# Forward pass of a four-stage, adaptively modulated sequence network

A Trainium2 kernel in Tile, and a series of changes to it. Each change is traced through the code, then its result is given.

The kernel runs four stages, listed in `L0` to `L3`, on a 256-token sequence held in `X` as eight 128-feature columns, with two context sequences beside it. Weight pieces stream from `wp` through the tag `w` of `w_p`; each is split into a float32r `hi` and a remainder `lo`, and `mm3` adds three products in PSUM. After the first shift and scale, which the start phase computes, modulation vectors come chunk by chunk from the generator `mod_groups`, which takes one piece of `mp` per chunk and works either on the PE with `S` or `S2`, or on DVE in `x_vector` with a replicated row of `crows`. The step lists fix the order in which work is traced, the start phase runs under `tc.manual_schedule` for PE, DVE and Activation, and Tile adds the semaphores and the slot waits.

## The inputs

The reference program's inputs, by name, type and shape:

~~~text
x: float32 [1, 256, 1024]
c: float32 [1, 1024]
ctx: float32 [1, 256, 1024]
c_ctx: float32 [1024]
norm_g: float32 [2, 1024]
mod_w: float32 [2, 1024, 3072]
mod_b: float32 [2, 3072]
ev_w_in: float32 [1, 1024, 5120]
ev_conv_w: float32 [1, 31, 1024]
ev_conv_b: float32 [1, 1024]
ev_ln_g: float32 [1, 1024]
ev_ln_b: float32 [1, 1024]
ev_sconv_w: float32 [1, 4, 1024]
ev_sconv_b: float32 [1, 1024]
ev_w_r: float32 [1, 2, 8, 128, 128]
ev_b_r: float32 [1, 2, 1024]
ev_w_i: float32 [1, 2, 8, 128, 128]
ev_b_i: float32 [1, 2, 1024]
ev_lam: float32 [1, 2, 1024]
ev_w_out: float32 [1, 2048, 1024]
od_w_in: float32 [1, 1024, 4096]
od_w_grp: float32 [1, 4, 512, 512]
od_scale: float32 [1, 2048]
od_w_out: float32 [1, 2048, 1024]
final_g: float32 [1024]
c_2: float32 [1, 1024]
ctx_2: float32 [1, 256, 1024]
c_ctx_2: float32 [1024]
w_mod_2: float32 [1, 1024, 6144]
b_mod_2: float32 [1, 6144]
g_mix_2: float32 [1, 1024]
g_ffn_2: float32 [1, 1024]
w_in_2: float32 [1, 1024, 5632]
lb_gamma_2: float32 [2, 2, 512]
g_norm_a_2: float32 [1, 128]
ln_v_g_2: float32 [1, 512]
ln_v_b_2: float32 [1, 512]
w_s_2: float32 [1, 4, 128, 128]
b_s_2: float32 [1, 4, 128]
w_pa_2: float32 [1, 512, 1024]
w_pb_2: float32 [1, 512, 1024]
w_o_2: float32 [1, 1024, 1024]
w_up_2: float32 [1, 1024, 5632]
w_down_2: float32 [1, 2816, 1024]
g_final_2: float32 [1024]
~~~

## The kernel

This version passes the check below. Parts that the changes do not touch are left out, as marked.

~~~python
from contextlib import ExitStack
import numpy as np
import concourse.bass as bass
import concourse.tile as tile
from concourse import mybir
F32 = mybir.dt.float32
F32R = mybir.dt.float32r
I32 = mybir.dt.int32
AF = mybir.ActivationFunctionType
ALU = mybir.AluOpType
PSUM = bass.MemoryType.PSUM
LR = 4
LS = 2
NW = 11
MB = (6, 0)
MLATE = 0
TAIL = 400
LSB = 3
FENCE0 = -1
NT2 = 8
EARLY = (1, 1)
NT4 = 11
NUP = 3
CV = [7, 8, 7, 8, 8, 5, 7, 8]
FENCE = -1
DIRECT = ('gv', 'so')
HOLD = ((), (), ())
LATE = [0, 2000, 600, 0]
SW = 512
SW_FROM = 0
START = [('w', 17), ('l', 4), ('x', 0), ('a', 0), ('y', 0), ('k', 0), ('w', 1), ('q', 0), ('w', 4), ('s', 0), ('f', 0), ('z', 0), ('r', 0), ('S', 0), ('a', 1), ('l', 2), ('k', 1), ('Z', 0), ('q', 1), ('f', 1), ('R', 0), ('a', 2), ('l', 2), ('r', 1), ('k', 2), ('q', 2), ('f', 2), ('s', 1), ('z', 1), ('R', 1), ('a', 3), ('l', 2), ('r', 2), ('k', 3), ('S', 1), ('Z', 1), ('q', 3), ('f', 3), ('R', 2), ('a', 4), ('l', 2), ('r', 3), ('k', 4), ('q', 4), ('f', 4), ('s', 2), ('z', 2), ('R', 3), ('a', 5), ('l', 2), ('r', 4), ('k', 5), ('S', 2), ('Z', 2), ('q', 5), ('f', 5), ('R', 4), ('a', 6), ('l', 2), ('r', 5), ('k', 6), ('q', 6), ('f', 6), ('s', 3), ('z', 3), ('R', 5), ('a', 7), ('l', 0), ('r', 6), ('k', 7), ('S', 3), ('Z', 3), ('q', 7), ('f', 7), ('R', 6), ('r', 7), ('R', 7), ('n', 1)]
L0 = [
    ('c', 0), ('glu', 5), ('cv', 3), ('sh', 5), ('d', 0), ('md', 1), ('cv', 5), ('ml', 1), ('glu', 4), ('md', 1),
    ('xb', 0), ('md', 1), ('md', 1), ('glu', 7), ('sh', 4), ('glu', 6), ('gb', 0), ('cv', 4), ('ml', 1), ('xb', 1),
    ('sh', 6), ('ml', 1), ('sh', 7), ('gb', 1), ('cv', 7), ('cv', 6), ('xb', 2), ('rb', 0), ('ml', 1), ('ln', 0),
    ('rb', 1), ('gb', 2), ('lb', 0), ('md', 1), ('xb', 3), ('md', 1), ('rb', 2), ('md', 1), ('gb', 3), ('ga', 1), ('ga', 0),
    ('ml', 1), ('co', 0), ('ml', 1), ('ml', 1), ('rb', 3), ('ml', 1), ('co', 1), ('ga', 2), ('co', 2), ('ra', 0),
    ('ga', 3), ('co', 3), ('ra', 2), ('ra', 1), ('ra', 3),
]
FIRST = [(), (('sh', 0),), (('sh', 1), ('cv', 0)), (('sh', 2), ('cv', 1), ('sh', 3), ('cv', 2))]
L1 = [
    ('u', 0, 0), ('u', 0, 1), ('ml', 1, 0), ('md', 1, 0), ('u', 1, 0), ('gate', 0, 0), ('gate', 1, 0), ('md', 1, 0),
    ('gate', 0, 1), ('grp', 0, 0), ('gate', 1, 1), ('row', 0, 0), ('u', 2, 0), ('u', 1, 1), ('gate', 2, 0),
    ('ml', 1, 0), ('u', 2, 1), ('grp', 1, 0), ('gate', 2, 1), ('row', 1, 1), ('row', 1, 0), ('grp', 2, 0),
# ... lines 45 to 47 left out
L2 = [
    ('vc', 1), ('vc', 0), ('f', 0), ('vt', 1), ('q', 1), ('md', 1), ('md', 1), ('f', 1), ('f', 2), ('md', 1), ('vt', 0),
    ('md', 1), ('md', 1), ('q', 0), ('f', 3), ('so', 0), ('ctx', 0), ('chunk', 0), ('gu', 0),
    ('intra', 0), ('intra', 1), ('gv', 0), ('ctx', 1), ('gv', 1), ('md', 1), ('inter', 0), ('inter', 1),
    ('chunk', 1), ('gu', 1), ('inter', 2), ('fn', 'gu'), ('inter', 4), ('so', 1), ('intra', 3), ('fn', 'gv'),
    ('ga', 0), ('md', 1), ('intra', 2), ('ml', 1), ('sgu', 0), ('inter', 3), ('ga', 1), ('ml', 1), ('ml', 1),
    ('inter', 5), ('inter', 6), ('gb', 0), ('gb', 2), ('ga', 2), ('inter', 7), ('ga', 3), ('ml', 1), ('oa', 0),
    ('gb', 3), ('fn', 'so'), ('gb', 1),
]
L2B = [('p', 0), ('p', 1), ('row', 0), ('p', 2), ('md', 1), ('p', 3), ('row', 1), ('row', 2), ('ml', 1), ('row', 3)]
L3 = [
    ('up', 0), ('up', 1), ('up', 2), ('up', 3), ('up', 4), ('down', 0), ('down', 1), ('up', 5), ('md', 1), ('up', 6),
    ('down', 2), ('up', 7), ('md', 1), ('up', 12), ('md', 1), ('up', 8), ('up', 9), ('up', 10), ('down', 3),
    ('md', 1), ('down', 4), ('up', 11), ('md', 1), ('down', 5), ('up', 20), ('up', 14), ('up', 13), ('up', 15),
    ('up', 16), ('up', 17), ('up', 18), ('down', 8), ('down', 6), ('down', 7), ('up', 19), ('up', 21), ('down', 9),
    ('down', 10),
]
ON_DVE = ('gate1', 'gate2', 'shift3', 'scale3', 'gate3')
LOADS = [('r', 0, 0), ('m', 1, 0), ('r', 0, 1), ('m', 2, 0), ('m', 3, 0), ('r', 1, 0), ('r', 1, 1), ('m', 4, 0), ('r', 2, 0), ('m', 5, 0), ('r', 2, 1), ('m', 6, 0), ('r', 3, 0), ('m', 7, 0), ('r', 3, 1), ('c', 0, 0)]
P = 128
D = 1024
KT = 8
T = 256
NF = 22
H = 4
TD = 12
GS = (0, 1)
VEC = [
    ("c", 8), ("c_ctx", 8), ("c_2", 8), ("c_ctx_2", 8), ("norm_g", 16), ("mod_b", 48),
    ("ev_conv_w", 256), ("taps", 8 * TD), ("ev_conv_b", 8), ("ev_ln_g", 8), ("ev_ln_b", 8), ("ev_sconv_w", 32),
    ("ev_sconv_b", 8), ("ev_b_r", 16), ("ev_b_i", 16), ("ev_lam", 16), ("od_scale", 16),
    ("final_g", 8), ("b_mod_2", 48), ("g_mix_2", 8), ("g_ffn_2", 8), ("lb_gamma_2", 16),
    ("g_norm_a_2", 1), ("g_final_2", 8),
]
VOFF = {}
# ... lines 83 to 86 left out
NV = _o
C_ID, C_SEL, C_SEL2, C_SEL4, C_MOD, C_CNT, C_MF, C_MB, C_RF = 0, 128, 136, 138, 142, 174, 430, 558, 686
NC = 942
def constants():
    a = np.zeros((P, NC), np.float32)
    a[:, C_ID:C_ID + P] = np.eye(P)
    for j in range(4):
        for i in range(2):
            a[32 * j + i, C_SEL + 2 * j + i] = 1.0
            a[32 * j + i, C_SEL2 + i] = 1.0
            a[32 * j + i, C_SEL4 + 2 * (j % 2) + i] = 1.0
    a[:, C_MOD:C_MOD + 32] = np.arange(P)[:, None] // 4 == np.arange(32)
    t = np.arange(64)
    for g, w in enumerate((2, 4, 8, 16)):
        cnt = np.minimum(t + w // 2, 64) - np.maximum(t - w // 2, 0)
        a[:, C_CNT + 64 * g:C_CNT + 64 * (g + 1)] = 1.0 / cnt
    s = np.arange(P)[:, None]
    u = np.arange(P)[None, :]
    same = (s // 64) == (u // 64)
    a[:, C_MF:C_MF + P] = same & (s <= u)
    a[:, C_MB:C_MB + P] = same & (s >= u)
    q = np.arange(T) % 64
    a[:, C_RF:C_RF + T] = q != 0
    return a
def pack(inp):
    def cols(w, lo, hi):
        return w[:, lo:hi]
    def piece_k8(*parts):
        ws = [p.reshape(KT, P, -1) for p in parts]
        return np.concatenate(ws, axis=2).transpose(1, 0, 2).reshape(P, 2048)
    def piece_rows(w):
        return w.reshape(2, P, D).transpose(1, 0, 2).reshape(P, 2048)
    wp = []
    ev = inp["ev_w_in"][0]
    for r, g in ((0, 0), (0, 1), (1, 0), (1, 1)):
        w = ev[512 * r:512 * (r + 1)]
        w = np.concatenate([w[:, 256 * g:256 * (g + 1)], w[:, D + 256 * g:D + 256 * (g + 1)]], axis=1)
        wp.append(w.reshape(4, P, 512).transpose(1, 0, 2).reshape(P, 2048))
    wr, wi = inp["ev_w_r"][0], inp["ev_w_i"][0]
    gates = np.stack([wr[0], wi[0], wr[1], wi[1]], axis=1).transpose(2, 0, 1, 3).reshape(P, 4, 1024).transpose(1, 0, 2)
    wo = inp["ev_w_out"][0]
    part = {
# ... lines 129 to 140 left out
    part = {
        "u": lambda g, j: piece_k8(od[:, 512 * g + 256 * j:512 * g + 256 * (j + 1)]),
        "gate": lambda g, j: piece_k8(od[:, 2048 + 512 * g + 256 * j:2048 + 512 * g + 256 * (j + 1)]),
        "grp": lambda g, j: inp["od_w_grp"][0][g].reshape(4, P, 512).transpose(1, 0, 2).reshape(P, 2048),
        "row": lambda g, j: piece_rows(oo[512 * g + 256 * j:512 * g + 256 * (j + 1)]),
    }
# ... lines 147 to 159 left out
    for name, m in L2B:
        if name == "p":
            ws = [w[:, 256 * m:256 * (m + 1)].reshape(4, P, 256) for w in (pa, pb)]
            wp.append(np.concatenate(ws, axis=0).transpose(1, 0, 2).reshape(P, 2048))
        elif name == "row":
            wp.append(piece_rows(w_o[256 * m:256 * (m + 1)]))
    up, dn = inp["w_up_2"][0], inp["w_down_2"][0]
    F = NF * P
    for name, m in L3:
        if name == "up":
            wp.append(piece_k8(up[:, 128 * m:128 * (m + 1)], up[:, F + 128 * m:F + 128 * (m + 1)]))
        elif name == "down":
            wp.append(piece_rows(dn[256 * m:256 * (m + 1)]))
    wp = np.stack(wp)
    mw, mw2 = inp["mod_w"], inp["w_mod_2"][0]
    m0, m1 = mw[0], mw[1]
    first = np.stack([np.concatenate([m0[:, P * k:P * (k + 1)], m0[:, D + P * k:D + P * (k + 1)]], axis=1)
                      for k in range(8)]).reshape(8, KT, P, 256).transpose(0, 2, 1, 3)
    full = lambda *w: np.concatenate(w, axis=1).reshape(8, P, 2048)
    half = lambda w: w.reshape(4, 2, P, D).transpose(0, 2, 1, 3).reshape(4, P, 2048)
    blk = lambda w, i: w[:, D * i:D * (i + 1)]
    mp = np.concatenate([first.reshape(8, P, 2048), full(blk(m0, 2), blk(m1, 0)), half(blk(m1, 1)),
                         half(blk(mw2, 0)), half(blk(mw2, 1)), half(blk(m1, 2).T), *(half(blk(mw2, i).T) for i in range(2, 6))])
    taps = np.concatenate([inp["ev_conv_w"][0], np.zeros((1, D), np.float32)]).reshape(8, 4, 8, 4, 32)
    taps = taps.transpose(4, 1, 2, 0, 3).reshape(P, 256)
    given = {**inp, "ev_conv_w": taps.T, "taps": inp["ev_conv_w"][0][:TD]}
    vec = np.concatenate([np.asarray(given[n]).reshape(-1, P) for n, _ in VEC], axis=0).T
    act = [np.asarray(inp[n][0]).T.reshape(KT, P, T).transpose(1, 0, 2) for n in ("x", "ctx", "ctx_2")]
    rep = lambda a: np.broadcast_to(np.asarray(a).reshape(1, 512), (P, 512))
    tok = np.concatenate([inp["w_s_2"][0].transpose(2, 0, 1).reshape(P, 512), rep(inp["b_s_2"]),
                          rep(inp["ln_v_g_2"]), rep(inp["ln_v_b_2"])], axis=1)
    arr = {"gates": gates, "wp": wp, "mp": mp, "vec": vec, "xT": act[0], "cT": act[1], "c2T": act[2], "tok": tok,
           "cst": constants(), "crow": np.stack([np.asarray(inp[n]).reshape(D) for n in ("c", "c_2")])}
    return {k: np.ascontiguousarray(v) for k, v in arr.items()}
def build(tc, gates, wp, mp, vec, xT, cT, c2T, tok, cst, crow, out, dbg=None):
    nc = tc.nc
    dbg = dbg or {}
    ctx = ExitStack()
    pool = lambda name, bufs=1, **kw: ctx.enter_context(tc.tile_pool(name=name, bufs=bufs, **kw))
    def tap(name, ap):
        if name in dbg:
            nc.sync.dma_start(dbg[name], ap)
# ... lines 202 to 205 left out
    def t4(name, shape=(P, 4, T), dt=F32):
        return wk.tile(list(shape), dt, name=name, tag="t4", bufs=NT4)
    def t2(name, shape=(P, 512), dt=F32):
        return wk.tile(list(shape), dt, name=name, tag="t2", bufs=NT2)
    def t1(name, shape=(P, T), dt=F32):
        return wk.tile(list(shape), dt, name=name, tag="t1", bufs=5)
    def pair(name, dt=F32):
        return [t4(f"{name}{i}", dt=dt) for i in range(2)]
    HH = con.tile([P, 2, 2, KT, T + 2], F32R, name="hh")
    def h_parts(seq, full=False):
        return [HH[:, i, seq, :, :] if full else HH[:, i, seq, :, 0:T] for i in range(2)]
    def bank(tag, bufs):
        return psum.tile([P, 512], F32, tag=tag, bufs=bufs, name=tag)
# ... lines 219 to 221 left out
    V = con.tile([P, NV], F32, name="V")
    nc.sync.dma_start(V, vec)
    X = con.tile([P, KT, T], F32, name="X")
    nc.sync.dma_start(X, xT)
    C = con.tile([P, C_CNT], F32, name="C")
    def v(name, i=0, n=1):
        o, _ = VOFF[name]
        return V[:, o + i:o + i + n]
# ... lines 230 to 233 left out
    ones = con.tile([P, P], F32, name="ones")
    nc.vector.memset(ones, 1.0)
    eps6 = con.tile([P, 1], F32, name="eps6")
    nc.vector.memset(eps6, 1e-6)
    eps12 = con.tile([P, 1], F32, name="eps12")
    nc.vector.memset(eps12, 1e-12)
    mhalf = con.tile([P, 2], F32, name="mhalf")
    nc.vector.memset(mhalf, -0.5)
    tables, fence = {}, []
    def order_after(i, before):
        tc.add_manual_dep(i, before.name, mybir.DependencyInfo(mybir.DependencyClass.NoSync, mybir.DependencyReason.DATA),
                          reason="engine order")
    def act(out, in_, func, **kw):
        i = nc.scalar.activation(out, in_, func, **kw).ins
        if "last" in tables:
            order_after(i, tables["last"])
        tables["last"] = i
        return i
    def table(name):
        i = nc.scalar.preload_act_table_set(name).ins
        if "last" in tables:
            order_after(i, tables["last"])
        tables["last"] = i
    def flat(ap):
        return ap.rearrange("p a t -> p (a t)")
    def split(hi, lo, src):
        a = nc.scalar.copy(hi, src).ins
        return a, nc.vector.tensor_tensor(out=lo, in0=src, in1=hi.bitcast(F32), op=ALU.subtract).ins
    npieces = wp.shape[0]
    raws, pieces, taken = [], [], [0]
    def halves(raw, width):
        hi, lo = (w_p.tile([P, 2048], F32R, name="w") for i in range(2))
        for c in range(0, 2048, width):
            c = slice(c, c + width)
            ops = split(hi[:, c], lo[:, c], raw[:, c])
            tables["split"] = ops[0]
            if fence:
                for a, b in zip(ops, fence[-1]):
                    order_after(a, b)
        return hi, lo
    def load_ahead(n_raw, n_split):
        while len(raws) < min(npieces, taken[0] + n_raw):
            r = w_p.tile([P, 2048], F32, name="w")
            nc.sync.dma_start(r, wp[len(raws)])
            raws.append(r)
        while len(pieces) < min(npieces, taken[0] + n_split):
            i = len(pieces)
            pieces.append(halves(raws[i], SW if i > SW_FROM else 2048))
            raws[i] = None
    def start_piece():
        r = w_p.tile([P, 2048], F32, name="w")
        raws.append(None)
        pieces.append(None)
        taken[0] += 1
        return r, wp[taken[0] - 1]
    def piece(last=False):
        load_ahead(LR, LSB if last else LS)
        taken[0] += 1
        p = pieces[taken[0] - 1]
        pieces[taken[0] - 1] = None
        return p
    def cut(pc, **kw):
        (k, n), = kw.items()
        return [w.rearrange(f"p ({k} m) -> p {k} m", **kw) for w in pc]
    def mm3(o, wh, wl, xh, xl, start, stop):
        nc.tensor.matmul(o, wh, xh, start=start, stop=False)
        nc.tensor.matmul(o, wh, xl, start=False, stop=False)
        nc.tensor.matmul(o, wl, xh, start=False, stop=stop)
    def mm_w(o, w, x, at, start, stop):
        if len(w) == 1:
            nc.tensor.matmul(o, w[0][at], x[0], start=start, stop=stop)
        else:
            mm3(o, w[0][at], w[1][at], x[0], x[1], start, stop)
    def mm_cols(o, w, j, h):
        for k in range(KT):
            mm_w(o, w, [x(k) if callable(x) else x[:, k, :] for x in h], np.s_[:, k, 128 * j:128 * (j + 1)], k == 0, k == KT - 1)
    def cols_both(o, w, j):
        for k in range(KT):
            mm_w(o, w, [HH[:, i, :, k, 0:T] for i in range(2)], np.s_[:, k, 128 * j:128 * (j + 1)], k == 0, k == KT - 1)
    def cols_split(pc, name):
        w = cut(pc, k=KT)
        o = []
        for j in range(2):
            b = mm_bank()
            c = np.s_[128 * j:128 * (j + 1)]
            for k in range(KT):
                nc.tensor.matmul(b, w[0][:, k, c], HH[:, :, 0, k, 0:T], start=k == 0, stop=False)
                nc.tensor.matmul(b[:, 0:T], w[1][:, k, c], HH[:, 0, 0, k, 0:T], start=False, stop=k == KT - 1)
            o.append(t1(name))
            nc.scalar.copy(o[j], b[:, T:512])
            nc.vector.tensor_tensor(out=o[j], in0=o[j], in1=b[:, 0:T], op=ALU.add)
        return o
    def cols2(pc, h):
        b = mm_bank()
        w = cut(pc, k=KT)
        for j in range(2):
            mm_cols(b[:, T * j:T * (j + 1)], w, j, h)
        return b
    def toks(o, w, h, s):
        for k in range(KT):
            a, b = h[0][:, k, 128 * s:128 * (s + 1)], h[1][:, k, 128 * s:128 * (s + 1)]
            nc.tensor.matmul(o, a, w[0][:, k, :], start=k == 0, stop=False)
            nc.tensor.matmul(o, a, w[1][:, k, :], start=False, stop=False)
            nc.tensor.matmul(o, b, w[0][:, k, :], start=False, stop=k == KT - 1)
    def mm_rows(banks, pc, x, first, last):
        w = cut(pc, k=2)
        for m in range(8):
            o = banks[m // 2][:, T * (m % 2):T * (m % 2 + 1)]
            for k in range(2):
                mm_w(o, w, x(k), np.s_[:, k, 128 * m:128 * (m + 1)],
                     first and k == 0 and m % 2 == 0, last and k == 1 and m % 2 == 1)
    def acc_of(acc, m):
        return acc[m // 2][:, T * (m % 2):T * (m % 2 + 1)]
    def small(name, n=2):
        return con.tile([P, n], F32, name=name, tag="small", bufs=4)
    def spread(col):
        dg = t1("dg", (P, 2, P))
        nc.vector.tensor_scalar(out=dg[:, 0, :], in0=ident, scalar1=col[:, 0:1], scalar2=None, op0=ALU.mult)
        nc.scalar.activation(dg[:, 1, :], ident, AF.Copy, scale=col[:, 1:2])
        b = ms_bank()
        for i in range(2):
            nc.tensor.matmul(b[:, 128 * i:128 * (i + 1)], ones, dg[:, i, :], start=i == 0, stop=i == 1)
        return b[:, 0:T]
    def rstd_of(ms, n, eps):
        c = small("rs")
        nc.vector.tensor_scalar(out=c, in0=ms, scalar1=1.0 / n, scalar2=eps, op0=ALU.mult, op1=ALU.add)
        nc.gpsimd.tensor_tensor(c, c, mhalf, ALU.pow)
        return spread(c)
    S = con.tile([P, KT, 32], F32, name="S")
    S2 = con.tile([P, KT, 32], F32, name="S2")
    nc.gpsimd.memset(S, 0.0)
    nc.gpsimd.memset(S2, 0.0)
    for s, a, b in ((S, "c", "c_ctx"), (S2, "c_2", "c_ctx_2")):
        act(s[:, :, 0], v(a, 0, 8), AF.Silu)
        act(s[:, :, 1], v(b, 0, 8), AF.Silu)
    warm_bank = [None]
    def warm(n):
        for i in range(n):
            nc.tensor.matmul(warm_bank[0][:, 0:P], ones, ones, start=True, stop=True)
    start_pm = {}
    def mod_load(k, load):
        w = w_p.tile([P, KT, 256], F32, name="w")
        load(w, mp[k].rearrange("p (k m) -> p k m", k=KT))
        start_pm[k] = w
    def mod_part(k):
        w, b = start_pm[k], ms_bank()
        for i in range(2):
            for j in range(4):
                nc.tensor.matmul(b[32 * j:32 * (j + 1), 0:256], S[:, 4 * i + j, :], w[:, 4 * i + j, :], start=i == 0, stop=i == 1)
        start_pm[k] = b
    def mod_row(k):
        b = start_pm[k]
        start_pm[k] = b, t1("row")
        nc.scalar.copy(start_pm[k][1], b[:, 0:256])
    def mod_start(k):
        b, row = start_pm.pop(k)
        pv = b[:, 256:260]
        for i in range(2):
            nc.tensor.matmul(pv[:, 2 * i:2 * (i + 1)], row[:, 128 * i:128 * (i + 1)], sel2, start=True, stop=True)
        two = lambda a: a.to_broadcast([P, 2])
        nc.vector.scalar_tensor_tensor(out=A0[:, k, :], in0=pv[:, 2:4], scalar=v("norm_g", k), in1=two(b1[:, k:k + 1]),
                                       op0=ALU.mult, op1=ALU.add)
        start_pm[k] = pv
    def mod_shift(k):
        nc.vector.tensor_scalar(out=S0[:, k, :], in0=start_pm.pop(k)[:, 0:2], scalar1=v("mod_b", k), scalar2=None, op0=ALU.add)
    md = {}
    def x_vector(block, c, w):
        name, s, bias = block
        if c == 0:
            md[name] = con.tile([P, 8, 1], F32, name=name)
        o = md[name]
        for i in range(2):
            nc.vector.scalar_tensor_tensor(out=w[:, i, :], in0=w[:, i, :], scalar=1.0, in1=s, op0=ALU.mult, op1=ALU.mult,
                                           accum_out=o[:, 2 * c + i, :])
        if c == 3:
            nc.vector.tensor_tensor(out=o[:, :, 0], in0=o[:, :, 0], in1=bias, op=ALU.add)
    crows = [con.tile([P, D], F32, name=f"crow{i}") for i in range(2)]
    def cond_rows():
        for i, r in enumerate(crows):
            c = crow[i:i + 1, :]
            nc.sync.dma_start(r, bass.AP(c.tensor, c.offset, [[0, P], [1, D]]))
            act(r, r, AF.Silu)
    def mod_groups():
        at = 8
        late = yield
        for blocks in ((("gate0", S, v("mod_b", 16, 8)), ("shift1", S, v("mod_b", 24, 8))), (("scale1", S, v("mod_b", 32, 8)),),
                       (("shift2", S2, v("b_mod_2", 0, 8)),), (("scale2", S2, v("b_mod_2", 8, 8)),),
                       (("gate1", crows[0], v("mod_b", 40, 8)),), (("gate2", crows[1], v("b_mod_2", 16, 8)),),
                       (("shift3", crows[1], v("b_mod_2", 24, 8)),), (("scale3", crows[1], v("b_mod_2", 32, 8)),),
                       (("gate3", crows[1], v("b_mod_2", 40, 8)),)):
            nb = len(blocks)
            chunks = 4 * nb
            pm = None
            for c in range(chunks):
                w = w_p.tile([P, 2048], F32, name="w")
                nc.sync.dma_start(w, mp[at])
                at += 1
                here = tc.cur_priority
                tc.cur_priority += late
                if blocks[0][0] in ON_DVE:
                    x_vector(blocks[0], c, w.rearrange("p (k m) -> p k m", k=2))
                    tc.cur_priority = here
                    late = yield
                    continue
                if c == 0:
                    pm = ms_bank()
                for j in range(4):
                    k, s = (c, blocks[j // 2][1]) if nb == 2 else (2 * c + j // 2, blocks[0][1])
                    nc.tensor.matmul(pm[32 * j:32 * (j + 1), :], s[:, k, :], w[:, 512 * j:512 * (j + 1)],
                                     start=c == 0, stop=c == chunks - 1)
                if c == chunks - 1:
                    row = t2("row")
                    nc.scalar.copy(row, pm)
                    pt = ms_bank()
                    n = 4 * nb
                    for b in range(4):
                        nc.tensor.matmul(pt[:, n * b:n * (b + 1)], row[:, 128 * b:128 * (b + 1)], sel if nb == 2 else sel4,
                                         start=True, stop=True)
                    pv = pt[:, 0:4 * n].rearrange("p (b h j i) -> p h b j i", b=4, h=nb, i=2)
                    tc.cur_priority = here + TAIL
                    for h, (name, _, bias) in enumerate(blocks):
                        o = con.tile([P, 8, 2], F32, name=name)
                        for i in range(2):
                            nc.vector.tensor_tensor(out=o[:, :, i].rearrange("p (j b) -> p b j", b=4), in0=pv[:, h, :, :, i],
                                                    in1=bias.rearrange("p (j b) -> p b j", b=4), op=ALU.add)
                        md[name] = o
                tc.cur_priority = here
                late = yield
    mods = mod_groups()
    next(mods)
    def mod_chunks(n, late=0):
        for _ in range(n):
            try:
                mods.send(late)
            except StopIteration:
                return
    def mod_vector(name):
        while name not in md:
            mod_chunks(1)
        return md[name]
    def scale_g(name, g, sc, i):
        a = con.tile([P, 8], F32, name=name)
        nc.vector.scalar_tensor_tensor(out=a, in0=sc[:, :, i], scalar=1.0, in1=g, op0=ALU.add, op1=ALU.mult)
        return a
    def shift_of(name, sc, i):
        a = con.tile([P, 8], F32, name=name)
        nc.vector.tensor_copy(a, sc[:, :, i])
        return a
    def modulate_k(k, xk, rs, a, sh, h):
        t = t1("xa")
        nc.vector.scalar_tensor_tensor(out=t, in0=xk, scalar=a, in1=rs, op0=ALU.mult, op1=ALU.mult)
        a = nc.scalar.activation(h[0][:, k, :], t, AF.Identity, bias=sh).ins
        b = nc.vector.scalar_tensor_tensor(out=h[1][:, k, :], in0=t, scalar=sh, in1=h[0][:, k, :].bitcast(F32),
                                           op0=ALU.add, op1=ALU.subtract).ins
        return a, b
    def modulate(x_ap, rs, a, sh, h):
        for k in range(KT):
            ops = modulate_k(k, x_ap(k), rs, a[:, k:k + 1], sh[:, k:k + 1], h)
            if k == FENCE:
                fence.append(ops)
    def token_sums(sums):
        ms = ms_bank()
        for i in range(2):
            nc.tensor.matmul(ms[:, i:i + 1], sums[:, 128 * i:128 * (i + 1)], ones[:, 0:1], start=i == 0, stop=i == 1)
        return ms
    def sumsq_all(xs):
        sq = pair("xsq")
        sums = sq[0][:, 2, :]
        for i in range(2):
            nc.scalar.activation(sq[i], xs[i], AF.Square)
        for i in range(2):
            nc.vector.tensor_tensor(out=sq[i][:, 0:2, :], in0=sq[i][:, 0:2, :], in1=sq[i][:, 2:4, :], op=ALU.add)
        nc.vector.tensor_tensor(out=sq[0][:, 0:2, :], in0=sq[0][:, 0:2, :], in1=sq[1][:, 0:2, :], op=ALU.add)
        nc.vector.tensor_tensor(out=sums, in0=sq[0][:, 0, :], in1=sq[0][:, 1, :], op=ALU.add)
        return token_sums(sums)
    def shift_columns(h, sh):
        two = lambda a: a[:, :, None].to_broadcast([P, KT, 2])
        nc.vector.tensor_copy(h[0][:, :, T:T + 2], two(sh))
        nc.vector.tensor_tensor(out=h[1][:, :, T:T + 2], in0=two(sh), in1=h[0][:, :, T:T + 2].bitcast(F32), op=ALU.subtract)
    def cols_early(pc, h, rs):
        w = cut(pc, k=KT)
# ... lines 515 to 521 left out
        for b in banks:
            t, c = t1("t"), small("c", 1)
            nc.scalar.copy(c, b[:, T:T + 1])
            nc.vector.tensor_tensor(out=t, in0=b[:, 0:T], in1=rs, op=ALU.mult)
            out.append((t, c))
        return out
    def residual(acc, gate, weight=None, hold=(), early=None):
        ms = ms_bank()
        o = ms[:, 0:T]
        for m in range(8):
            pairs = m < 6
            with tc.high_priority():
                tables["sum"] = nc.vector.scalar_tensor_tensor(out=X[:, m, :], in0=acc_of(acc, m), scalar=gate[:, m:m + 1],
                                                               in1=X[:, m, :], op0=ALU.mult, op1=ALU.add).ins
                if pairs and m % 2 == 0:
                    continue
# ... lines 538 to 547 left out
                else:
                    s1 = t1("s1")
                    kw = {} if weight is None else {"scale": weight[:, m:m + 1]}
                    tables["square"] = nc.scalar.activation(s1, X[:, m, :], AF.Square, **kw).ins
            for s in ([s1[:, 0, :], s1[:, 1, :]] if m == 5 else [s1]):
                nc.tensor.matmul(o, ones, s, start=m == 1, stop=m == 7)
        if early:
            a, h = early
            for m in range(8):
                nc.scalar.activation(h[0][:, m, 0:T], X[:, m, :], AF.Copy, scale=a[:, m:m + 1])
                nc.vector.scalar_tensor_tensor(out=h[1][:, m, 0:T], in0=X[:, m, :], scalar=a[:, m:m + 1],
                                               in1=h[0][:, m, 0:T].bitcast(F32), op0=ALU.mult, op1=ALU.subtract)
        if hold:
            b = mm_bank()
# ... lines 562 to 564 left out
    def plain_sums():
        sums = []
        for i in range(4):
            sq, s1 = t2("sq2", (P, 2, T)), t1("s1")
            nc.scalar.activation(sq, X[:, 2 * i:2 * i + 2, :], AF.Square)
            nc.vector.tensor_tensor(out=s1, in0=sq[:, 0, :], in1=sq[:, 1, :], op=ALU.add)
            if i % 2:
                nc.vector.tensor_tensor(out=s1, in0=s1, in1=sums.pop(), op=ALU.add)
            sums.append(s1)
        ms = ms_bank()
        for i in range(2):
            nc.tensor.matmul(ms[:, 0:T], ones, sums[i], start=i == 0, stop=i == 1)
        return ms
    def rstd_wide(ms, bias):
        r = t1("rs")
        act(r, ms[:, 0:T], AF.Ln, scale=1.0 / D, bias=bias)
        act(r, r, AF.Exp, scale=-0.5)
        return r
    lbm, om, omn, e0, e1 = (con.tile([P, 8], F32, name=n) for n in ("lbm", "om", "omn", "e0", "e1"))
    with ExitStack() as st0:
        lp = st0.enter_context(tc.tile_pool(name="l0", bufs=1))
        ct = pair("ct")
        ctk = lambda k: ct[k // 4][:, k % 4, :]
        b1 = con.tile([P, 8], F32, name="b1")
        nc.vector.scalar_tensor_tensor(out=b1, in0=v("mod_b", 8, 8), scalar=1.0, in1=v("norm_g", 0, 8), op0=ALU.add, op1=ALU.mult)
        A0 = con.tile([P, 8, 2], F32, name="A0")
        S0 = con.tile([P, 8, 2], F32, name="S0")
# ... lines 592 to 602 left out
        def norm_sums():
            norm["ms"] = ms_bank()
            for i in range(4):
                nc.tensor.matmul(norm["ms"][:, 0:T], ones, sq[i // 2][:, i % 2, :], start=i == 0, stop=i == 3)
        pcs = {}
        in_order = []
        def load(out, in_):
            i = nc.sync.dma_start(out, in_).ins
            if in_order:
                order_after(i, in_order[-1])
            in_order.append(i)
        def rows_in(s, g):
            if s % 2 == 0:
                pcs["raw", g] = start_piece()
                pcs[s // 2, g] = [pcs["raw", g][0]]
            raw, src = pcs["raw", g]
            c = slice(1024 * (s % 2), 1024 * (s % 2) + 1024)
            load(raw[:, c], src[:, c])
        def context_in(i, j):
            for i in range(2):
                load(ct[i], cT[:, 4 * i:4 * i + 4, :])
        def context():
            rs = rstd_of(norm["ctx"][:, 0:2], D, 1e-6)
            for k in range(KT):
                modulate_k(k, ctk(k), rs, A0[:, k, 1:2], S0[:, k, 1:2], hc)
        def features(k):
            t = t1("xa")
            nc.vector.scalar_tensor_tensor(out=t, in0=X[:, k, :], scalar=A0[:, k, 0:1], in1=rsx, op0=ALU.mult, op1=ALU.mult)
            mod_shift(k)
            nc.scalar.activation(hx[0][:, k, :], t, AF.Identity, bias=S0[:, k, 0:1])
            tables["low"] = nc.vector.scalar_tensor_tensor(out=hx[1][:, k, :], in0=t, scalar=S0[:, k, 0:1],
                                                           in1=hx[0][:, k, :].bitcast(F32), op0=ALU.add, op1=ALU.subtract).ins
        def half_piece(s, g, low):
            if s % 2 == 0 and not low:
                pcs[s // 2, g] += [w_p.tile([P, 2048], F32R, name="w") for i in range(2)]
            raw, hi, lo = pcs[s // 2, g]
            width = 512 if (s, g) == (0, 0) else 1024
            for c in range(1024 * (s % 2), 1024 * (s % 2) + 1024, width):
                c = slice(c, c + width)
                if low:
                    tables["low"] = nc.vector.tensor_tensor(out=lo[:, c], in0=raw[:, c], in1=hi[:, c].bitcast(F32),
                                                            op=ALU.subtract).ins
                else:
                    nc.scalar.copy(hi[:, c], raw[:, c])
        def rows(k, g):
            w = cut(pcs[k // 4, g][1:], k=4)
            for wp_, hp in ((0, 0), (0, 1), (1, 0)):
                for i in range(4):
                    nc.tensor.matmul(acc_of(acc[g], i), w[wp_][:, k % 4, 128 * i:128 * (i + 1)], hx[hp][:, k, :],
                                     start=k == 0 and i % 2 == 0 and wp_ + hp == 0, stop=k == KT - 1 and i % 2 == 1 and wp_ == 1)
        loads = iter(LOADS)
        with tc.manual_schedule(engines={mybir.EngineType.PE, mybir.EngineType.DVE, mybir.EngineType.Activation}):
            for step, s in START:
                if step == "l":
                    for _ in range(s):
                        what, i, j = next(loads)
                        {"r": rows_in, "m": lambda k, _: mod_load(k, load), "c": context_in}[what](i, j)
                elif step == "a":
                    mod_part(s)
# ... lines 662 to 665 left out
                elif step == "n":
                    load_ahead(LR, s)
                    tables["last"] = tables["split"]
                elif step == "y":
                    rsx = rstd_wide(norm["ms"], eps6)
# ... lines 671 to 687 left out
        sp = con.tile([P, 16], F32, name="sp")
        spn = con.tile([P, 16], F32, name="spn")
# ... lines 690 to 708 left out
        nc.vector.tensor_tensor(out=om, in0=g0, in1=g1, op=ALU.max)
        nc.vector.tensor_tensor(out=e0, in0=g0, in1=om, op=ALU.subtract)
        nc.vector.tensor_tensor(out=e1, in0=g1, in1=om, op=ALU.subtract)
        act(e0, e0, AF.Exp)
        act(e1, e1, AF.Exp)
# ... lines 714 to 722 left out
        UW = 284 - U0
        ups = [lp.tile([P, 287], F32, name=f"up{i}") for i in range(NUP)]
# ... lines 725 to 727 left out
        def parts(src):
            r = t2("yh", dt=F32R), t2("yl", dt=F32R)
            split(*r, src)
            return [a.rearrange("p (k t) -> p k t", k=2) for a in r]
        def glu(m, a, g):
            sg = t1("sg")
            first = act(sg, g, AF.Tanh, scale=0.5)
            up = up_of[m] = ups[len(up_of) % NUP]
            last = nc.vector.scalar_tensor_tensor(out=up[:, 15:15 + T], in0=sg, scalar=1.0, in1=a, op0=ALU.add, op1=ALU.mult)
            return first, last.ins
        def shift(m):
            up = up_of[m]
            four = fours[m] = lp.tile([P, 4, UW], F32, name="four", tag="four", bufs=2)
            for i in range(4):
                u = up[32 * i:32 * (i + 1), U0:U0 + UW]
                nc.sync.dma_start(four[:, i, :], bass.AP(u.tensor, u.offset, [list(u.ap[0]), [1, 4], [1, UW]]))
        def conv(m):
# ... lines 745 to 747 left out
            order_after(nc.vector.tensor_tensor(out=dg.rearrange("p j i f -> p (j i) f"), in0=cmod[:, None, :].to_broadcast([P, 4 * n, 32]),
                                                in1=v("ev_conv_w", 32 * m + 4 * n0, 4 * n)[:, :, None].to_broadcast([P, 4 * n, 32]),
                                                op=ALU.mult).ins, tables["low"])
            b = side_bank()
            for j in range(n):
# ... lines 753 to 765 left out
        def side_bank():
            return mm_bank() if rows_begun else acc_bank()
# ... lines 768 to 773 left out
        def glu_piece(m):
            b = cols2(piece(), hx)
            glu(m, b[:, 0:T], b[:, T:512])
# ... lines 777 to 871 left out
        def conv_root(va):
            rsl = t1("rsl")
            nc.scalar.copy(rsl, rstd_of(va[:, 0:2], D, 1e-5))
            return rsl
        gas, conv_y = {}, {}
        def ga_piece(m):
            gas[m] = t2("sa", (P, 2, T))
            act(flat(gas[m]), cols2(piece(), hx), AF.Silu)
        def conv_out(m, rsl):
            ln = t2("ln", (P, 2, T))
            nc.vector.tensor_tensor(out=ln, in0=cv[m // 2][:, 2 * (m % 2):2 * (m % 2) + 2, :],
                                    in1=rsl[:, None, :].to_broadcast([P, 2, T]), op=ALU.mult)
            for q in range(2):
                k = 2 * m + q
                act(ln[:, q, :], ln[:, q, :], AF.Silu, scale=v("ev_ln_g", k), bias=v("ev_ln_b", k))
            nc.vector.tensor_tensor(out=ln, in0=ln, in1=gas[m], op=ALU.mult)
            return parts(flat(ln))
# ... lines 889 to 929 left out
    with ExitStack() as st1:
        lp = st1.enter_context(tc.tile_pool(name="l1", bufs=1))
# ... lines 932 to 935 left out
        PW = 79
        cnts = lp.tile([P, C_MF - C_CNT], F32, name="cnts")
        nc.gpsimd.dma_start(cnts, cst[:, C_CNT:C_MF])
        bp = [lp.tile([P, 8, PW], F32, name=f"bp{i}") for i in range(2)]
# ... lines 940 to 944 left out
        def pool_in(g, j):
# ... lines 946 to 956 left out
            for lev in range(g + 1):
# ... lines 958 to 960 left out
                dst = lp.tile([P, 8, PW], F32, name="bx", tag=f"bx{lev % 2}")
# ... lines 962 to 969 left out
        def pool_gate(g, j):
            if j == 0:
                sg_[g] = t4("sg1")
            if first[0]:
                for i, (t, c) in enumerate(cols_early(piece(), first.pop(), rs1)):
                    act(sg_[g][:, 2 * j + i, :], t, AF.Silu, bias=c)
                first.append(None)
            else:
                act(flat(sg_[g][:, 2 * j:2 * j + 2, :]), cols2(piece(), hx), AF.Silu)
# ... lines 979 to 995 left out
        def pool_rows(g, j):
            zh, zl = z_[g]
            if not acc:
                acc.extend(acc_bank() for i in range(4))
            rows[0] += 1
            mm_rows(acc, piece(rows[0] == 8), lambda k: (zh[:, 2 * j + k, :], zl[:, 2 * j + k, :]), rows[0] == 1, rows[0] == 8)
        def second_context():
            c2 = pair("c2")
            for i in range(2):
                nc.gpsimd.dma_start(c2[i], c2T[:, 4 * i:4 * i + 4, :])
            c2k = lambda k: c2[k // 4][:, k % 4, :]
            ms = sumsq_all(c2)
            rsc = rstd_of(ms[:, 0:2], D, 1e-6)
            ac2 = scale_g("ac2", v("g_mix_2", 0, 8), mod_vector("scale2"), 1)
            hc = h_parts(1)
            modulate(c2k, rsc, ac2, shift_of("sc2", mod_vector("shift2"), 1), hc)
            return hc
# ... lines 1013 to 1027 left out
        fg2 = con.tile([P, KT], F32, name="fg2")
        half = con.tile([P, KT], F32, name="half")
# ... lines 1030 to 1047 left out
    with ExitStack() as st2:
        lp = st2.enter_context(tc.tile_pool(name="l2", bufs=1))
        tk = lp.tile([P, 2048], F32, name="tk")
        nc.gpsimd.dma_start(tk, tok)
        masks = lp.tile([P, NC - C_MF], F32, name="masks")
# ... lines 1053 to 1055 left out
        def values(m, dst, h):
            if m not in held:
                held[m] = cut(piece(), k=KT)
            b = mm_bank()
            for s in range(2):
                toks(b[:, T * s:T * (s + 1)], held[m], h, s)
            nc.scalar.copy(dst[:, :, T * m:T * (m + 1)], b.rearrange("p (a t) -> p a t", a=2))
# ... lines 1063 to 1073 left out
        def forget_log(d, which):
            kk, ll = hg[d][2:4] if which else hg[d][0:2]
            if not lnexp:
                table("natural_log_exp_and_others")
                lnexp.append(1)
            for h in range(H):
                i = 4 * d + h
                act(ll[:, h, :], kk[:, h, :], AF.Ln, scale=om[:, i:i + 1], bias=lbm[:, i:i + 1])
                nc.vector.tensor_scalar(out=kk[:, h, :], in0=kk[:, h, :], scalar1=omn[:, i:i + 1],
                                        scalar2=om[:, i:i + 1], op0=ALU.mult, op1=ALU.add)
        def transposed(src, name):
            r = []
            for s in range(2):
                tb = ms_bank()
                for h in range(H):
                    nc.tensor.transpose(tb[:, 128 * h:128 * (h + 1)], src[:, h, 128 * s:128 * (s + 1)], ident)
                r.append(t2(name))
                nc.scalar.copy(r[s], tb)
            return r
# ... lines 1093 to 1114 left out
        def chunk_in(d):
# ... lines 1116 to 1122 left out
            mid = con.tile([P, 16, 1], F32, name="mid", tag="mid")
            nc.vector.tensor_scalar(out=mid, in0=bl, scalar1=0.5, scalar2=None, op0=ALU.mult)
            dec = con.tile([P, 16], F32, name="dec", tag="dec", bufs=2)
            act(dec, bl[:, :, 0], AF.Exp)
            em = con.tile([P, 16, 1], F32, name="em", tag="em")
# ... lines 1128 to 1173 left out
        def gate_raw(name, m):
            if name in ("so", "gu") and "hch" not in raw2:
                raw2["hch"] = w_p.tile([P, 2, 4, T], F32, name="w")
# ... lines 1177 to 1201 left out
        def gate_fn(name):
            if name not in DIRECT:
                act(flat(raw2[name]), flat(raw2[name]), fns[name])
# ... lines 1205 to 1219 left out
        def sgu():
            gv, gu = raw2["gv"], raw2["gu"]
            for n in range(2):
                g = gv[:, n, :]
                bs = con.tile([P, 6], F32, name="bs", tag="bs")
                bm = con.tile([P, 2], F32, name="bm", tag="bm")
                rv = con.tile([P, 1], F32, name="rv", tag="rv")
# ... lines 1227 to 1282 left out
        gate2 = con.tile([P, 8], F32, name="gate2h")
# ... lines 1284 to 1335 left out
def kernel(**inputs):
# ... lines 1337 to 1343 left out
    for name, a in arrays.items():
        feed[f"in_{name}"] = a
        args[name] = nc.dram_tensor(f"in_{name}", a.shape, mybir.dt.from_np(a.dtype), kind="ExternalInput").ap()
    args["out"] = nc.dram_tensor("out_0", (P, KT, T), F32, kind="ExternalOutput").ap()
# ... lines 1348 to 1353 left out
~~~

## The check

Each version is built for the chip and then run in the instruction-level simulator with its race detector on. The run must end, and the outputs must be finite and agree with the reference within bounds. A version can fail by a data race (a PSUM bank conflict among them), a semaphore race, a deadlock, NaN or inf, wrong values, a read of memory that it has not written, or a refusal by the build. The simulator fills memory that was never written with NaN and refuses most reads of bytes that still belong to an earlier tile. Tile gives a tile its slot at its first write; tiles of one tag take their slots in the order in which the code first writes them, while other ready work may be reordered; a deadlock over slots is found when the kernel is built.

## Change 1, to the kernel above

~~~diff
--- before.py
+++ after.py
@@ -62,7 +62,7 @@
     ('up', 16), ('up', 17), ('up', 18), ('down', 8), ('down', 6), ('down', 7), ('up', 19), ('up', 21), ('down', 9),
     ('down', 10),
 ]
-ON_DVE = ('gate1', 'gate2', 'shift3', 'scale3', 'gate3')
+ON_DVE = ('scale1', 'gate0', 'gate1', 'gate2', 'shift3', 'scale3', 'gate3')
 LOADS = [('r', 0, 0), ('m', 1, 0), ('r', 0, 1), ('m', 2, 0), ('m', 3, 0), ('r', 1, 0), ('r', 1, 1), ('m', 4, 0), ('r', 2, 0), ('m', 5, 0), ('r', 2, 1), ('m', 6, 0), ('r', 3, 0), ('m', 7, 0), ('r', 3, 1), ('c', 0, 0)]
 P = 128
 D = 1024
@@ -175,11 +175,10 @@
     m0, m1 = mw[0], mw[1]
     first = np.stack([np.concatenate([m0[:, P * k:P * (k + 1)], m0[:, D + P * k:D + P * (k + 1)]], axis=1)
                       for k in range(8)]).reshape(8, KT, P, 256).transpose(0, 2, 1, 3)
-    full = lambda *w: np.concatenate(w, axis=1).reshape(8, P, 2048)
     half = lambda w: w.reshape(4, 2, P, D).transpose(0, 2, 1, 3).reshape(4, P, 2048)
     blk = lambda w, i: w[:, D * i:D * (i + 1)]
-    mp = np.concatenate([first.reshape(8, P, 2048), full(blk(m0, 2), blk(m1, 0)), half(blk(m1, 1)),
-                         half(blk(mw2, 0)), half(blk(mw2, 1)), half(blk(m1, 2).T), *(half(blk(mw2, i).T) for i in range(2, 6))])
+    mp = np.concatenate([first.reshape(8, P, 2048), half(blk(m1, 0)), half(blk(mw2, 0)), half(blk(m1, 1).T),
+                         half(blk(m0, 2).T), half(blk(mw2, 1)), half(blk(m1, 2).T), *(half(blk(mw2, i).T) for i in range(2, 6))])
     taps = np.concatenate([inp["ev_conv_w"][0], np.zeros((1, D), np.float32)]).reshape(8, 4, 8, 4, 32)
     taps = taps.transpose(4, 1, 2, 0, 3).reshape(P, 256)
     given = {**inp, "ev_conv_w": taps.T, "taps": inp["ev_conv_w"][0][:TD]}
@@ -416,8 +415,8 @@
     def mod_groups():
         at = 8
         late = yield
-        for blocks in ((("gate0", S, v("mod_b", 16, 8)), ("shift1", S, v("mod_b", 24, 8))), (("scale1", S, v("mod_b", 32, 8)),),
-                       (("shift2", S2, v("b_mod_2", 0, 8)),), (("scale2", S2, v("b_mod_2", 8, 8)),),
+        for blocks in ((("shift1", S, v("mod_b", 24, 8)),), (("shift2", S2, v("b_mod_2", 0, 8)),),
+                       (("scale1", crows[0], v("mod_b", 32, 8)),), (("gate0", crows[0], v("mod_b", 16, 8)),), (("scale2", S2, v("b_mod_2", 8, 8)),),
                        (("gate1", crows[0], v("mod_b", 40, 8)),), (("gate2", crows[1], v("b_mod_2", 16, 8)),),
                        (("shift3", crows[1], v("b_mod_2", 24, 8)),), (("scale3", crows[1], v("b_mod_2", 32, 8)),),
                        (("gate3", crows[1], v("b_mod_2", 40, 8)),)):
~~~

The change computes `scale1` and `gate0` through `x_vector` with `crows[0]`, loads `shift1` alone, and reorders the modulation blocks together with `mp`. Two things are to be checked: whether `mod_vector` returns `md["scale1"]` and `md["gate0"]` only once all four chunks and the bias add are traced, and whether the packed order and layout of `mp` match the blocks in `mod_groups`.

`x_vector` enters the tile in the table at its first chunk: under `if c == 0:` stands `md[name] = con.tile([P, 8, 1], F32, name=name)`. Each chunk writes columns `2 * c` and `2 * c + 1`, and the bias is added at `c == 3`. `mod_vector` pulls chunks only `while name not in md`, so chunk 0 already ends its loop.

Every block now takes four chunks, which makes `gate0` chunks 13 to 16. `L0` lists seven `('md', 1)` and eight `('ml', 1)` steps. These fifteen chunks finish `shift1`, `shift2` and `scale1`, and stop at `c == 2` of `gate0`. When layer 0's gate is wanted, `gate0` is a key and nothing more is pulled. Columns 6 and 7 have no earlier writer, while `residual` takes `gate[:, m:m + 1]` for all eight `m`. Unwritten SBUF is read; the bias, also missing, would come after that.

In `mp`, pieces 8 to 27 hold `shift1`, `shift2`, `scale1`, `gate0` and `scale2`, transposed for the two in `ON_DVE`. The packing matches; the early key decides.

Verdict: it reads memory that it has not written, or goes out of bounds.

Result: the version read memory that it had not written, or went out of bounds.

~~~text
RuntimeError: Attempt to read data for sbuf tensor gate0_2594 (id: 271) accessed memory that's uninitialized
~~~

## Change 2, to the kernel above

~~~diff
--- before.py
+++ after.py
@@ -63,7 +63,7 @@
     ('down', 10),
 ]
 ON_DVE = ('gate1', 'gate2', 'shift3', 'scale3', 'gate3')
-LOADS = [('r', 0, 0), ('m', 1, 0), ('r', 0, 1), ('m', 2, 0), ('m', 3, 0), ('r', 1, 0), ('r', 1, 1), ('m', 4, 0), ('r', 2, 0), ('m', 5, 0), ('r', 2, 1), ('m', 6, 0), ('r', 3, 0), ('m', 7, 0), ('r', 3, 1), ('c', 0, 0)]
+LOADS = [('m', 1, 0), ('r', 0, 0), ('r', 0, 1), ('m', 2, 0), ('m', 3, 0), ('r', 1, 0), ('r', 1, 1), ('m', 4, 0), ('r', 2, 0), ('m', 5, 0), ('r', 2, 1), ('m', 6, 0), ('r', 3, 0), ('m', 7, 0), ('r', 3, 1), ('c', 0, 0)]
 P = 128
 D = 1024
 KT = 8
~~~

The change swaps the first two entries of `LOADS`, so that the load of modulation part 1 is issued before the first row piece. Two things are to be checked: whether the new first-write order of the `w_p` tiles lets each get a slot under the order of `START`, and whether `start_piece` still pairs each row piece with its own index in `wp`.

`START` opens with `('w', 17), ('l', 4)`, so one step still issues the first four entries: the pieces of `('m', 1, 0)`, `('r', 0, 0)`, `('r', 0, 1)` and `('m', 2, 0)`. Only the first two first writes change places. The row tile cannot be released early, because `('r', 1, 0)` still has to fill its second half; yet with it in front, the part-1 tile got a slot in the kernel. Now the part-1 tile is in front, which holds no more slots, and the tiles before both are the same. From the third entry on, the set of written tiles is identical. Part 1 is read at `('a', 1)` and the row half by the splits, both traced after `('l', 4)`.

In the printed code `start_piece` is reached only from `rows_in` when `s % 2 == 0`; `mod_load` does not touch `taken`. The even row entries still come as (0, 0), (0, 1), (2, 0), (2, 1), so they take `wp` indices 0 to 3. `pack` appends the starting pieces as `((0, 0), (0, 1), (1, 0), (1, 1))`, the same keys after `s // 2`.

Verdict: it passes the check.

Result: the version passed the check.

## Change 3, to the kernel above

~~~diff
--- before.py
+++ after.py
@@ -15,7 +15,7 @@
 MB = (6, 0)
 MLATE = 0
 TAIL = 400
-LSB = 3
+LSB = 2
 FENCE0 = -1
 NT2 = 8
 EARLY = (1, 1)
~~~

The change lowers `LSB` from 3 to 2, so that `piece(last=True)` splits one piece fewer ahead. Two things are to be checked: whether the new order in which raw, `hi` and `lo` tiles of `w_p` are first written lets every slot be released in time, and whether each entry of `pieces` is split before `piece` takes it.

Let t be `taken[0]` at a call with `last` true. The call before it split through index t. `load_ahead(4, 2)` now traces raws through t+3 and splits through t+1. At that split three raws (t+1 to t+3) and the `hi` and `lo` of t and t+1 are live: seven `w` tiles, besides those of `mod_groups` and `hch`, which the change leaves alone. With 3, the further split of t+2 held six split tiles and two raws, eight. The next call loads raw t+4 and splits t+2, with three raws and four split tiles, again seven. That is the pattern of the calls with `LS = 2`, until `npieces` cuts it short. A raw is released by its split and a piece by its matmuls. So demand falls at this call, and at the next it is the seven that ordinary calls already need; no new slot wait closes a circle.

For `piece`, the second loop of `load_ahead` runs until `len(pieces)` is `min(npieces, taken[0] + 2)`, which exceeds `taken[0]` while a piece remains. Index t is therefore filled before `p = pieces[taken[0] - 1]`. `raws` reaches `min(npieces, taken[0] + 4)` first, so `raws[i]` exists for each split, and the piece order is unchanged.

Verdict: it passes the check.

Result: the version passed the check.
